# A change to a kernel

A Trainium2 kernel in Tile. Each change is traced through the code before it is run; then its result is given, and at the end why.

## The inputs

From the reference program:

~~~python
D_MODEL = 1024
BATCH = 1
SEQ = 1024
DEPTH = 2
HEAD_DIM = 64
A_Q_HEADS = 8
A_KV_HEADS = 2
A_GROUP = A_Q_HEADS // A_KV_HEADS
WINDOW = 128
BLOCK = 128
B_HEADS = 8
A_WIDTH = A_Q_HEADS * HEAD_DIM
A_KV_WIDTH = A_KV_HEADS * HEAD_DIM
B_WIDTH = B_HEADS * HEAD_DIM
ATTN_WIDTH = A_WIDTH + B_WIDTH
ATTN_SPLITS = (A_WIDTH, A_KV_WIDTH, A_KV_WIDTH, B_WIDTH, B_WIDTH, B_WIDTH, B_HEADS, ATTN_WIDTH)
ATTN_IN = sum(ATTN_SPLITS)
REL_BUCKETS = 32
REL_MAX_EXACT = 16
REL_MAX_DIST = 128
LRU_WIDTH = D_MODEL
LRU_BLOCKS = 8
LRU_BLOCK_W = LRU_WIDTH // LRU_BLOCKS
CONV_WIDTH = 4
LRU_C = 8.0
N_ATTN_LAYERS = (DEPTH + 1) // 2
N_LRU_LAYERS = DEPTH // 2
EPS = 1e-6
kernel_name = "hybrid_swa_fox_rglru_adaln"
_drawn_inputs = setup_inputs
def setup_inputs(seed: int = 0) -> dict:
    key = jax.random.key(seed)
    ks = jax.random.split(key, 22)
    nrm = lambda k, shape, s: jax.random.normal(k, shape, jnp.float32) * s
    a0 = jax.random.uniform(ks[19], (N_LRU_LAYERS, LRU_WIDTH), jnp.float32, 0.9, 0.999) ** (1.0 / LRU_C)
    return {
        "x": nrm(ks[0], (BATCH, SEQ, D_MODEL), 1.0),
        "c": nrm(ks[1], (BATCH, D_MODEL), 1.0),
        "rel_bias": nrm(ks[2], (REL_BUCKETS, A_Q_HEADS), 0.2),
        "norm_g": 1.0 + nrm(ks[3], (DEPTH, D_MODEL), 0.05),
        "ada_w": nrm(ks[4], (DEPTH, D_MODEL, 3 * D_MODEL), 0.3 * D_MODEL ** -0.5),
        "ada_b": nrm(ks[5], (DEPTH, 3 * D_MODEL), 0.02),
        "attn_w_in": nrm(ks[6], (N_ATTN_LAYERS, D_MODEL, ATTN_IN), D_MODEL ** -0.5),
        "attn_sinks": nrm(ks[7], (N_ATTN_LAYERS, A_Q_HEADS), 0.5),
        "attn_b_f": jax.random.uniform(ks[8], (N_ATTN_LAYERS, B_HEADS), jnp.float32, 1.0, 4.0),
        "attn_w_out": nrm(ks[9], (N_ATTN_LAYERS, ATTN_WIDTH, D_MODEL), ATTN_WIDTH ** -0.5),
        "lru_w_in": nrm(ks[10], (N_LRU_LAYERS, D_MODEL, 2 * LRU_WIDTH), D_MODEL ** -0.5),
        "lru_conv_w": nrm(ks[11], (N_LRU_LAYERS, CONV_WIDTH, LRU_WIDTH), CONV_WIDTH ** -0.5),
        "lru_conv_b": nrm(ks[12], (N_LRU_LAYERS, LRU_WIDTH), 0.02),
        "lru_w_a": nrm(ks[13], (N_LRU_LAYERS, LRU_BLOCKS, LRU_BLOCK_W, LRU_BLOCK_W), LRU_BLOCK_W ** -0.5),
        "lru_b_a": nrm(ks[14], (N_LRU_LAYERS, LRU_WIDTH), 0.02),
        "lru_w_x": nrm(ks[15], (N_LRU_LAYERS, LRU_BLOCKS, LRU_BLOCK_W, LRU_BLOCK_W), LRU_BLOCK_W ** -0.5),
        "lru_b_x": nrm(ks[16], (N_LRU_LAYERS, LRU_WIDTH), 0.02),
        "lru_lambda": jnp.log(a0) - jnp.log1p(-a0),
        "lru_w_out": nrm(ks[17], (N_LRU_LAYERS, LRU_WIDTH, D_MODEL), LRU_WIDTH ** -0.5),
        "final_g": 1.0 + nrm(ks[18], (D_MODEL,), 0.05),
    }
def setup_inputs(seed=0):
    import zlib
    import numpy as np
    out = dict(_drawn_inputs(seed))
    spreads = {}
    factors = {'rel_bias': 8.0,
     'norm_g': 7.075,
     'ada_b': 2.854,
     'attn_sinks': 200.0,
     'attn_b_f': 3.761,
     'lru_conv_b': 4.899,
     'lru_b_a': 42.905,
     'lru_b_x': 36.412}
    for name, (base, spread) in spreads.items():
        noise = np.random.default_rng([zlib.crc32(name.encode()), seed]).standard_normal(out[name].shape)
        drawn = base * np.exp(spread * noise) if base else spread * noise
        out[name] = __import__('jax').numpy.asarray(drawn.astype(out[name].dtype))
    for name, factor in factors.items():
        out[name] = (out[name] * factor).astype(out[name].dtype)
    return out
~~~

## The kernel

This version passes the check below. Parts that the changes do not touch are left out, as marked.

~~~python
import collections
import math
from contextlib import ExitStack, contextmanager, nullcontext
import numpy as np
import concourse.bass as bass
import concourse.tile as tile
from concourse import mybir
from concourse.masks import make_identity
from concourse._compat import with_exitstack
F32 = mybir.dt.float32
F32R = mybir.dt.float32r
AF = mybir.ActivationFunctionType
ALU = mybir.AluOpType
PSUM = bass.MemoryType.PSUM
WARM = 6
EARLY = 12
NS = 5
FIRST = 18
AHEAD = 4
RUN = 32
P = 128
S = 1024
D = 1024
KT = D // P
HALF = 512
NB = S // P
BIG = 3.0e38
EPS = 1e-6
C_C, C_G0, C_G1, C_FG = 0, 8, 16, 24
C_AB0, C_AB1 = 32, 56
C_CW, C_CB, C_BA, C_BX, C_LAM = 80, 112, 120, 128, 136
NCOL = 144
T_AK, T_AQ, T_GATE, T_BQ, T_BK, T_BV = 0, 1, 5, 13, 17, 21
def r32(ap):
    return ap.bitcast(F32)
# ... lines 36 to 59 left out
):
# ... lines 61 to 63 left out
        def __init__(self, name, engine):
            self.name, self.engine = name, engine
        def __getattr__(self, op):
            issue = getattr(self.engine, op)
            def traced(*args, **kw):
                ins = issue(*args, **kw)
                if self.name in ordered:
                    tc.keep_in_program_order(ins)
                return ins
            return traced
    @contextmanager
    def paced(name):
        ordered.add(name)
        yield
        ordered.discard(name)
    act, dve, gp = Queue("act", nc.scalar), Queue("dve", nc.vector), Queue("gp", nc.gpsimd)
    pe, sync = Queue("pe", nc.tensor), Queue("sync", nc.sync)
    ALL = {"act", "dve", "gp", "pe", "sync"}
    def copy(out, in_, scale=1.0):
        act.activation(out, in_, AF.Copy, scale=scale)
    def mul(eng, out, a, b):
        eng.tensor_tensor(out=out, in0=a, in1=b, op=ALU.mult)
    def add(eng, out, a, b):
        eng.tensor_tensor(out=out, in0=a, in1=b, op=ALU.add)
    def sub(eng, out, a, b):
        eng.tensor_tensor(out=out, in0=a, in1=b, op=ALU.subtract)
# ... lines 90 to 92 left out
    const = ctx.enter_context(tc.tile_pool(name="const", bufs=1))
    wp = ctx.enter_context(tc.tile_pool(name="wp", bufs=1))
    hl = ctx.enter_context(tc.tile_pool(name="hl", bufs=1))
    dram = ctx.enter_context(tc.tile_pool(name="dram", bufs=1, space=bass.MemoryType.DRAM))
    psA = ctx.enter_context(tc.tile_pool(name="psA", bufs=2, space=PSUM))
    psB = ctx.enter_context(tc.tile_pool(name="psB", bufs=2, space=PSUM))
    start = ctx.enter_context(ExitStack())
    psX = [start.enter_context(tc.tile_pool(name="psX", bufs=1, space=PSUM))]
    def ps_mm(name):
        return psA.tile([P, 512], F32, tag="mm", name=name)
    def ps_s(name):
        return psB.tile([P, 512], F32, tag="s", name=name)
    def ps_t(name):
        return psX[0].tile([P, 512], F32, tag="t", name=name)
    def hl_tile(slot, name, dt=F32R):
        return hl.tile([P, KT, HALF], dt, tag=f"hl{slot}", name=name)
    def ps_o(name):
        return psA.tile([P, 512], F32, tag="o", name=name)
    ident = const.tile([P, P], F32, name="ident")
    make_identity(nc, ident)
    ones = const.tile([P, P], F32, name="ones")
    gp.memset(ones, 1.0)
    tiny = const.tile([P, 1], F32, name="tiny")
    gp.memset(tiny, 1e-30)
    tiny2 = const.tile([P, 1], F32, name="tiny2")
    col = const.tile([P, NCOL], F32, name="col")
    sync.dma_start(col, cols)
    nsink = const.tile([P, 8], F32, name="nsink")
    bfb = const.tile([P, 8], F32, name="bfb")
    def log1p_exp_neg_abs(out, z, pool, shape, tag):
        n = [0]
        def t():
            n[0] += 1
            return pool.tile(shape, F32, tag=f"{tag}{n[0]}", name=f"{tag}{n[0]}", bufs=1)
# ... lines 127 to 136 left out
    cact = const.tile([P, KT], F32, name="cact")
    ce = const.tile([P, KT], F32, name="ce")
# ... lines 139 to 145 left out
    gyp = l0.enter_context(tc.tile_pool(name="gyp", bufs=2, reuse_waits="tile"))
    l0a = ctx.enter_context(ExitStack())
    at = l0a.enter_context(tc.tile_pool(name="at", bufs=2, reuse_waits="tile"))
    NP = 4
    BUFS = {"P": NP, "Q": 4, "KH": 3, "KL": 4, "yr": 1}
    def t4(tag, name, dt=F32, bufs=None):
        bufs = bufs or BUFS[tag]
        return at.tile([P, 1024], dt, tag=tag, name=name, bufs=bufs)
    xh = []
    for h in range(2):
        t = gyp.tile([P, KT, HALF], F32, tag="gy", name=f"x_{h}")
        xh.append(t)
    mm = pe.matmul
    def tp(out, in_):
        pe.transpose(out, in_, ident)
    mod = const.tile([P, 2, 24], F32, name="mod")
    gsc = const.tile([P, 2, KT], F32, name="gsc")
    crow = const.tile([P, S], F32, name="crow")
    def mod_dot(t, row, lay, j, initial):
        dve.tensor_tensor_reduce(
            out=t, in0=t, in1=row, op0=ALU.mult, op1=ALU.add, scale=1.0, scalar=initial,
            accum_out=mod[:, lay, j : j + 1],
        )
    def mod_first(c, part):
        j = 8 * part + c
        mod_dot(parts[c][part], crow_ps, 0, j, col[:, C_AB0 + j : C_AB0 + j + 1])
        if part:
            g = col[:, C_G0 + c : C_G0 + c + 1]
            act.activation(gsc[:, 0, c : c + 1], mod[:, 0, j : j + 1], AF.Identity, bias=g, scale=g)
    def scale_of(lay, k0, k1):
        g0 = C_G0 + 8 * lay
        dve.scalar_tensor_tensor(
            out=gsc[:, lay, k0:k1], in0=mod[:, lay, 8 + k0 : 8 + k1], scalar=1.0, in1=col[:, g0 + k0 : g0 + k1],
            op0=ALU.add, op1=ALU.mult,
        )
    def norm_sums(sq, w, name, ps=None):
        psq, steps = sum_steps(sq, w, name, ps)
        for f in steps:
            f()
        return psq
    def sum_steps(sq, w, name, ps=None):
        psq = (ps or ps_t)(f"psq_{name}")
        sq = sq if isinstance(sq, list) else [sq]
        def step(n, i):
            mm(
                psq[:, 2 * i : 2 * i + 2], sq[n][:, i * P : (i + 1) * P], ones[:, 0:2],
                start=(n == 0 and i == 0), stop=(n + 1 == len(sq) and i + 1 == w // P),
            )
        return psq, [lambda n=n, i=i: step(n, i) for n in range(len(sq)) for i in range(w // P)]
    def rstd_of(psq, w, pool, tags, name, ps=None):
        nt = w // P
        v, t = (psq[:, i * P : i * P + 2 * nt] for i in (1, 2))
        y = pool.tile([P, 8], F32, tag="ny", name=f"ny_{name}", bufs=2)[:, : 2 * nt]
# ... lines 199 to 204 left out
        vb = pool.tile([P, nt, P], F32, tag=tags[0], name=f"vb_{name}", bufs=2)
        dve.tensor_copy(vb, v.rearrange("p (i two) -> p i two", two=2)[:, :, 0:1].to_broadcast([P, nt, P]))
        def spread():
            prs = (ps or ps_t)(f"rs_{name}")
            for i in range(nt):
                tp(prs[:, i * P : (i + 1) * P], vb[:, i])
            if ps:
                return prs
            rs = pool.tile([P, w], F32, tag=tags[1], name=f"rsb_{name}", bufs=2)
            copy(rs, prs[:, :w])
            return rs, prs
        return spread
    def modulate_in(h, k, prs):
        x, b = xh[h][:, k], mod[:, 0, k : k + 1]
        dve.scalar_tensor_tensor(out=x, in0=prs, scalar=gsc[:, 0, k : k + 1], in1=x, op0=ALU.mult, op1=ALU.mult)
        act.activation(hh[h][:, k], x, AF.Identity, bias=b)
        act.activation(x, x, AF.Identity, bias=b)
        sub(gp, hlo[h][:, k], x, r32(hh[h][:, k]))
    def split(raw, hi, lo, eng=gp):
        copy(hi, raw)
        sub(eng, lo, raw, r32(hi))
    def load_w(src, shape, name):
        raw = wp.tile(shape, F32, tag="raw", name=f"raw_{name}", bufs=3)
        sync.dma_start(raw, src)
        return raw
    def split_w(src, shape, name):
        return split_raw(load_w(src, shape, name), shape, name)
    def split_raw(raw, shape, name):
        hi = wp.tile(shape, F32R, tag="whi", name=f"whi_{name}", bufs=4)
        lo = wp.tile(shape, F32R, tag="wlo", name=f"wlo_{name}", bufs=4)
        split(raw, hi, lo)
        return hi, lo
    def load_tile(src, name):
        parts = [split_w(src[:, 4 * i : 4 * i + 4], [P, 4, P], f"{name}_{i}") for i in range(2)]
        return [(parts[k // 4][0][:, k % 4], parts[k // 4][1][:, k % 4]) for k in range(KT)]
    def load_raw(src, name):
        return [(load_w(src[:, 4 * i : 4 * i + 4], [P, 4, P], f"{name}_{i}"), f"{name}_{i}") for i in range(2)]
    def half_of(raw):
        hi, lo = split_raw(raw[0], [P, 4, P], raw[1])
        return [(hi[:, k], lo[:, k]) for k in range(4)]
    pending = collections.deque()
    def gemm(ps, w, xhi, xlo, ks=range(KT), first=True, last=True):
        for k in ks:
            whi, wlo = w[k]
            for i, (a, b) in enumerate(((whi, xhi), (wlo, xhi), (whi, xlo))):
                mm(ps, a, b[:, k], start=(first and k == ks[0] and i == 0), stop=(last and k == ks[-1] and i == 2))
                if pending:
                    pending.popleft()()
    def gemm4(ps, w, xhi, xlo, ks=range(KT), last=True, low_x=False):
        steps = []
        for g in range(0, len(ks), 4):
            three = [[(w[k][0], xhi[:, k]), (w[k][1], xhi[:, k]), (w[k][0], xlo[:, k])] for k in ks[g : g + 4]]
            i, j = (1, 2) if low_x else (2, 1)
            steps += [t[m] for t in three for m in (0, i)] + [t[j] for t in three]
        for n, (a, b) in enumerate(steps):
            mm(ps, a, b, start=(n == 0), stop=(last and n + 1 == len(steps)))
            if pending:
                pending.popleft()()
    hh, hlo = [hl_tile(0, "hh_0")], [hl_tile(1, "hlo_0")]
    def proj(ti, name, use):
        w = load_tile(wt[ti], name)
        for h in range(2):
            ps = ps_mm(f"ps_{name}_{h}")
            gemm(ps, w, hh[h], hlo[h])
            use(h, ps)
    gy = [None, None]
    def use_gate(i, h, ps):
        sg = at.tile([P, HALF], F32, tag="pth", name=f"sg_{i}_{h}")
        act.activation(sg, ps, AF.Sigmoid)
        mul(dve, gy[h][:, i], ps, sg)
    wtags = iter(["KH"] * 3 + ["Q"] * 4 + ["KL"] * 2 + ["yr"])
    def start_tile(name):
        return t4(next(wtags), name, F32R)
# ... lines 278 to 280 left out
    def load_start(k):
        raws[k] = wp.tile([P, 4, P], F32, tag="whi", name=f"raws4_{k}", bufs=4)
        sync.dma_start(raws[k], wg4[:, k])
        if k % 4 == 0:
            rawb[k] = load_w(wg1[:, k : k + 4], [P, 4, P], f"raws1_{k}")
    def split_start(k):
        split(raws[k], *(t[:, k % 2] for t in four[k // 2]))
        if k % 4 == 0:
            split(rawb[k], *(t[:, k : k + 4] for t in one))
    def start_w(i, k):
        return tuple(t[:, k % 2, i] for t in four[k // 2]) if i < 4 else tuple(t[:, k] for t in one)
    def load_x(h):
        for k0, k1 in ((0, 2), (2, 4), (4, 6), (6, 7), (7, 8)):
            sync.dma_start(xh[h][:, k0:k1], xT[:, h, k0:k1])
    hl_ada = {}
    parts = {}
    def load_block(c):
        if c < 4:
            if c % 2 == 0:
                hl_ada[c // 2] = hl.tile([P, 2, 2, S], F32, tag=f"hl{2 + c // 2}", name=f"ada0_{c}")
            parts[c] = [hl_ada[c // 2][:, c % 2, i] for i in range(2)]
        elif c == 6:
            t = at.tile([P, 2, S], F32, tag="V", name=f"ada0_{c}")
# ... lines 304 to 309 left out
    def squares(h):
        x = xh[h]
        t = at.tile([P, 4, HALF], F32, tag="V", name=f"sq_{h}")
        sq = [t[:, i] for i in range(4)]
        sq += [at.tile([P, HALF], F32, tag=t, name=f"sq_{t}_{h}_{i}") for t in ("pth", "ptl") for i in range(2)]
# ... lines 315 to 328 left out
    vb8 = at.tile([P, KT, P], F32, tag="P", name="vb8", bufs=NP)
    gp.tensor_copy(vb8, cact.unsqueeze(2).to_broadcast([P, KT, P]))
    pw = ps_o("warm")
    def warm(n):
        for _ in range(n):
            mm(pw[:, :P], ones, ones, start=True, stop=True)
    warm(EARLY)
    crow_ps = psX[0].tile([P, S], F32, name="crow_ps")
# ... lines 337 to 350 left out
    def gate_w(i):
        return wt[T_GATE + i]
    def gate_raw(i):
        t = t4("P", f"raw_gate_{i}").rearrange("p (k e) -> p k e", k=KT)
        sync.dma_start(t, gate_w(i))
        return [(t[:, 4 * n : 4 * n + 4], f"gate_{i}_{n}") for n in range(2)]
    ws, graw = [[]], {}
    for c in range(KT):
# ... lines 359 to 365 left out
        if c == 3:
            graw[NS] = []
            for n in range(2):
                t = wp.tile([P, 4, P], F32, tag="wlo", name=f"raw_gate_{n}", bufs=4)
# ... lines 370 to 388 left out
    psX[0] = ctx.enter_context(tc.tile_pool(name="psT", bufs=2, space=PSUM))
    sync.dma_start(nsink, sinks.partition_broadcast(P))
    sync.dma_start(bfb, b_f.partition_broadcast(P))
    rbt = at.tile([32, 8], F32, tag="rbt", name="rbt", bufs=1)
    sync.dma_start(rbt, rel_bias)
    gy[0] = gyp.tile([P, KT, HALF], F32, tag="gy", name="gy_0")
    gy[1] = gyp.tile([P, KT, HALF], F32, tag="gy", name="gy_1")
    hh.append(hl_tile(2, "hh_1"))
    hlo.append(hl_tile(3, "hlo_1"))
    def gate_first(i):
        use_gate(i, 0, sps[i])
    ws.append(half_of(graw[NS + 1][0]) + half_of(graw[NS + 1][1]))
    kl7 = [t4("KL", f"ws7_{i}", F32R).rearrange("p (k e) -> p k e", k=KT) for i in range(2)]
    for i, (raw, _) in enumerate(graw[NS + 2]):
# ... lines 403 to 428 left out
    def fetch():
        while blocks and room[len(blocks[0])] < 3 - len(blocks[0]):
            u = blocks.popleft()
            n = len(u)
            room[n] += 1
            t = at.tile([P, 2, S], F32, tag="V", name=f"ada_{u[0]}") if n == 2 else t4("P", f"ada_{u[0]}").unsqueeze(1)
            sync.dma_start(t, ada[:, u[0] : u[0] + n])
            for i, m in enumerate(u):
                chunks[m] = t[:, i], n if i + 1 == n else 0
    def mod_row(t, m):
        lay, c0 = ((0, 16), (1, 0), (1, 8), (1, 16))[m // KT]
        j = c0 + m % KT
        ab = C_AB0 + 24 * lay + j
        mod_dot(t, crow, lay, j, col[:, ab : ab + 1])
    def mod_steps(n):
        for _ in range(n):
            t, n = chunks.pop(ndone[0])
            mod_row(t, ndone[0])
            ndone[0] += 1
            if n:
                room[n] -= 1
            fetch()
    NV = 264
    wvs, fraw = [], []
    def load_v(i):
        if i == 0:
            fraw.append(at.tile([P, KT, 8], F32, tag="sp5", name="wfr", bufs=1))
            sync.dma_start(fraw[0], wv[:, :, 128:136])
        return [load_w(wv[:, 4 * i : 4 * i + 4, c : c + P], [P, 4, P], f"wv_{i}_{c}") for c in (0, 136)]
    def split_v(i, raws):
        whi = at.tile([P, 4, NV], F32R, tag="KH", name=f"wvh_{i}", bufs=3)
        wlo = at.tile([P, 4, NV], F32R, tag="Q", name=f"wvl_{i}", bufs=4)
        split(fraw[0][:, 4 * i : 4 * i + 4], whi[:, :, 128:136], wlo[:, :, 128:136])
        for raw, c in zip(raws, (0, 136)):
            split(raw, whi[:, :, c : c + P], wlo[:, :, c : c + P])
        wvs.append((whi, wlo))
    fetch()
    oht = at.tile([32, 384], F32, tag="ptl", name="oht")
    sync.dma_start(oht, onehot)
    mrow = at.tile([8, 384], F32, tag="ptl", name="mrow")
# ... lines 469 to 475 left out
    rd = dram.tile([8, RUN, 384], F32, name="rd")
# ... lines 477 to 498 left out
    def vtile(name):
        return at.tile([P, NB, 2, P], F32R, tag="V", name=name, bufs=2)
    va, vb0 = vtile("va"), vtile("vb0")
    z = at.tile([P, NB + 1, 8], F32, tag="fz", name="fz", bufs=1)
# ... lines 503 to 521 left out
    lf = at.tile([P, NB + 1, 8], F32, tag="lf", name="lf", bufs=1)
    log1p_exp_neg_abs(lf, z, at, [P, NB + 1, 8], "sp")
    dve.scalar_tensor_tensor(out=lf, in0=z, scalar=0.0, in1=lf, op0=ALU.min, op1=ALU.subtract)
    sp, nsp = (const.tile([P, KT], F32, name=n) for n in ("sp", "nsp"))
    dve.tensor_scalar(out=nsp, in0=lf[:, NB], scalar1=8.0, scalar2=None, op0=ALU.mult)
    dve.tensor_scalar(out=sp, in0=lf[:, NB], scalar1=-8.0, scalar2=None, op0=ALU.mult)
    gd = dram.tile([8, NB, S], F32, name="gd")
# ... lines 529 to 557 left out
    def use_q(q, name):
        def use(h, ps):
            o = slice(h * HALF, (h + 1) * HALF)
            for hd, (a, b) in enumerate(((0, 64), (64, 0))):
                copy(q[hd][a : a + 64, o], ps[a : a + 64], scale=-0.125)
                dve.scalar_tensor_tensor(
                    out=q[hd][b : b + 64, o], in0=ps[a : a + 64], scalar=-0.125,
                    in1=r32(q[hd][a : a + 64, o]), op0=ALU.mult, op1=ALU.subtract,
                )
        return use
    def use_k(kh, kl):
        def use(h, ps):
            o = slice(h * HALF, (h + 1) * HALF)
            for hd, (a, b) in enumerate(((0, 64), (64, 0))):
                copy(kh[hd][a : a + 64, o], ps[a : a + 64])
                lo = kl[hd][a : a + 64, o]
                sub(dve, lo, ps[a : a + 64], r32(kh[hd][a : a + 64, o]))
                sync.dma_start(r32(kh[hd][b : b + 64, o]), r32(kh[hd][a : a + 64, o]))
                sync.dma_start(r32(kl[hd][b : b + 64, o]), r32(lo))
        return use
    def qtiles(name):
        return [t4("Q", f"{name}_{i}", F32R) for i in range(2)]
    def scores(ps, q, n, kh, kl, ks):
        nq = slice(n * P, (n + 1) * P)
        mm(ps, q[:, nq], kh[:, ks], start=True, stop=False)
        mm(ps, q[:, nq], kl[:, ks], start=False, stop=True)
    dripping = []
    def split_t(pt, w, name):
        hi = at.tile([P, HALF], F32R, tag="pth", name=f"pth_{name}")
        lo = at.tile([P, HALF], F32R, tag="ptl", name=f"ptl_{name}")
        with paced("act") if dripping else nullcontext():
            copy(hi[:, :w], pt[:, :w])
        sub(dve, lo[:, :w], pt[:, :w], r32(hi[:, :w]))
        return hi, lo
    def gather(o, y, hd, j):
        a, b = ((0, 64), (64, 0))[hd]
        tmp = at.tile([P, 2, P], F32, tag="tmp", name="tmp")
        copy(tmp[a : a + 64], o[b : b + 64])
        add(dve, y[a : a + 64, 2 * j : 2 * j + 2], o[a : a + 64], tmp[a : a + 64])
    def inverse(rs, n0, n, name):
        rs = rs[:, n0 : n0 + n]
        dve.reciprocal(rs, rs)
        rb = []
        for i in range(0, n, 2):
            rb.append(at.tile([P, 2, 2, 64], F32, tag="rb", name=f"rb_{name}_{i}"))
            gp.tensor_copy(rb[-1], rs[:, i : i + 2].unsqueeze(3).to_broadcast([P, 2, 2, 64]))
        return rb
    def spread_rb(pt, rb):
        for r in range(2 * len(rb)):
            tp(pt[:, r * P : (r + 1) * P], rb[r // 2][:, r % 2].rearrange("p a b -> p (a b)"))
    def finish(y, pt, ti, n0, n, eng=gp):
        h, off = n0 // 4, (n0 % 4) * P
        g = gy[h][:, ti, off : off + n * P]
        mul(dve, g, pt, g)
        mul(eng, g, g, y[:, n0 : n0 + n].rearrange("p a b -> p (a b)"))
    def heads_out(name):
        y = t4("yr", f"y_{name}", bufs=1).rearrange("p (n q) -> p n q", n=NB)
        rs = at.tile([P, NB, 2], F32, tag="rs", name=f"rs_{name}")
        return y, rs
    def unit_a(p, j, q, kh, kl, out):
        kv = p // 2
        box = {}
        def score(r):
            y, rs = out()
            if r == 0:
                box["pr"] = t4("P", f"pA_{p}_{j}").rearrange("p (r h k) -> p r h k", r=2, h=2)
                box["sk"] = at.tile([P, 2, 2], F32, tag="sk", name=f"skA_{p}_{j}")
# ... lines 625 to 628 left out
            mn = at.tile([P, 2], F32, tag="mn", name=f"mn{nm}")
            k0 = max(n - 1, 0) * P
            c0 = 0 if n else P
            for hd in range(2):
                scores(ps[:, hd * 256 : (hd + 1) * 256], q()[hd], n, kh[kv], kl[kv], slice(k0, k0 + 256))
            for hd in range(2):
                hx = 2 * p + hd
                sc = ps[:, hd * 256 : (hd + 1) * 256]
                dve.tensor_tensor_reduce(
                    out=pr_[:, r, hd, c0:256], in0=sc[:, 0 : 256 - c0], in1=bias[hx // 4][:, hx % 4, c0:256],
                    op0=ALU.add, op1=ALU.min, scale=1.0, scalar=nsink[:, hx : hx + 1],
                    accum_out=mn[:, hd : hd + 1],
                )
                act.activation(
                    pr_[:, r, hd, c0:256], pr_[:, r, hd, c0:256], AF.Exp, bias=mn[:, hd : hd + 1], scale=-1.0,
                    accum_out=rs[:, n, hd : hd + 1],
                )
            sub(gp, sk[:, r], mn, nsink[:, 2 * p : 2 * p + 2])
            if r:
                act.activation(sk, sk, AF.Exp)
                add(gp, rs[:, 2 * j : 2 * j + 2], rs[:, 2 * j : 2 * j + 2], sk)
        def turn(r):
            n = 2 * j + r
            nm = f"A_{p}_{n}"
            pt = ps_t(f"pt{nm}")
            f0 = 0 if n else 1
            for f in range(f0, 2):
                for hd in range(2):
                    i = (f - f0) * 2 + hd
                    tp(pt[:, i * P : (i + 1) * P], box["pr"][:, r, hd, f * P : (f + 1) * P])
            box[r] = split_t(pt, (2 - f0) * 256, nm)
            if r and j % 2:
                box["rb"] = inverse(out()[1], 2 * j - 2, 4, f"A_{p}_{j}")
        def product(r):
            n = 2 * j + r
            f0 = 0 if n else 1
            if r == 0:
                box["o"] = ps_o(f"oA_{p}_{j}")
            o = box["o"]
            for i, src in enumerate(box[r]):
                for f in range(f0, 2):
                    mm(
                        o[:, r * 256 : (r + 1) * 256], va[:, n - 1 + f, kv],
                        src[:, (f - f0) * 256 : (f - f0 + 1) * 256],
                        start=(f == f0 and i == 0), stop=(f == 1 and i == 1),
                    )
            if r:
                ov = o.rearrange("p (r h q) -> p r h q", r=2, h=2)
                for hd in range(2):
                    gather(ov[:, :, hd], out()[0], hd, j)
        def end():
            pt = ps_t(f"rbT_A_{p}_{j}")
            spread_rb(pt, box["rb"])
            finish(out()[0], pt, p, 2 * j - 2, 4, dve if j == 3 else gp)
        two = range(2)
        return {
            "S": [(0.43, lambda r=r: score(r)) for r in two],
            "T": [(0.43, lambda r=r: turn(r)) for r in two],
            "V": [(0.43, lambda r=r: product(r)) for r in two],
            "E": [(0.43, end)] * (j % 2),
            "P": 1,
        }
    def pieces(n):
        e = (n + 1) * P
        if e <= 512:
            return [(0, max(e, 256), e)]
        a = (e // P + 1) // 2 * P
        return [(0, a, a), (a, e, e)]
    def unit_b(p, hd, j, src, out):
        hx = 2 * p + hd
        prs, box = [], {}
        def score(r, i):
            q, kh, kl, v = src()
            y, rs = out()
            n = 2 * j + r
            e = (n + 1) * P
            nm = f"B_{hx}_{n}"
            if i == 0:
                pr_ = t4("P", f"p{nm}")
                prs.append(pr_)
                sync.dma_start(pr_[:, :e], gd[hx, n, :e].partition_broadcast(P))
                gp.affine_select(
                    out=pr_[:, n * P : e], in_=pr_[:, n * P : e], pattern=[[-1, P]], compare_op=ALU.is_ge,
                    fill=BIG, base=0, channel_multiplier=1,
                )
                box["mn"] = at.tile([P, 2], F32, tag="mn", name=f"mn{nm}")
            pr_, mn = prs[r], box["mn"]
            a, b, bu = pieces(n)[i]
            ps = ps_s(f"s{nm}_{i}")
            scores(ps[:, : b - a], q[hd], n, kh[hd], kl[hd], slice(a, b))
            dve.tensor_tensor_reduce(
                out=pr_[:, a:bu], in0=ps[:, : bu - a], in1=pr_[:, a:bu], op0=ALU.add, op1=ALU.min,
                scale=1.0, scalar=BIG if i == 0 else mn[:, 0:1], accum_out=mn[:, i : i + 1],
            )
            if i == len(pieces(n)) - 1:
                act.activation(
                    pr_[:, :e], pr_[:, :e], AF.Exp, bias=mn[:, i : i + 1], scale=-1.0,
                    accum_out=rs[:, n, hd : hd + 1],
                )
                if hd and r:
                    box["rb"] = inverse(rs, 2 * j, 2, f"B_{p}_{j}")
        def turn(mg):
            nm = f"B_{hx}_{j}_{mg}"
            pt = ps_t(f"pt{nm}")
            where, w = [], 0
            for m in (2 * mg, 2 * mg + 1):
                r0 = 1 if m == 2 * j + 1 else 0
                where.append((m, r0, w))
                for r in range(r0, 2):
                    tp(pt[:, w : w + P], prs[r][:, m * P : (m + 1) * P])
                    w += P
            box[mg] = (where, *split_t(pt, w, nm))
        def product(mg):
            v = src()[3]
            if mg == 0:
                box["o"] = ps_o(f"oB_{hx}_{j}")
                if hd:
                    spread_rb(box["o"][:, 256:512], box["rb"])
            o = box["o"]
            where, hi, lo = box.pop(mg)
            for i, t in enumerate((hi, lo)):
                for m, r0, w0 in where:
                    mm(
                        o[:, r0 * P : 256], v[:, m, hd], t[:, w0 : w0 + (2 - r0) * P],
                        start=(m == 0 and i == 0), stop=(m == 2 * j + 1 and i == 1),
                    )
            if mg == j:
                gather(o[:, 0:256].rearrange("p (r q) -> p r q", r=2), out()[0], hd, j)
                if hd:
                    finish(out()[0], o[:, 256:512], 4 + p, 2 * j, 2, dve if j == 3 else gp)
        return {
            "S": [
                (2 * max(b - a, 128) / 2400, lambda r=r, i=i: score(r, i))
                for r in range(2) for i, (a, b, _) in enumerate(pieces(2 * j + r))
            ],
            "T": [(0.43, lambda m=m: turn(m)) for m in range(j + 1)],
            "V": [(0.43 + 0.22 * (hd and m == 0), lambda m=m: product(m)) for m in range(j + 1)],
            "E": [],
            "P": 2,
        }
    def use_v(v, name):
        def use(h, ps):
            t = at.tile([P, HALF], F32, tag="tv", name=f"vt_{name}_{h}", bufs=1)
            copy(t, ps)
            def later():
                pt = ps_t(f"vT_{name}_{h}")
                for i in range(4):
                    tp(pt[:, i * P : (i + 1) * P], t[:, i * P : (i + 1) * P])
                for hd in range(2):
                    src = pt.rearrange("p (t h d) -> p t h d", t=4, h=2)[:, :, hd]
                    o = v[:, 4 * h : 4 * h + 4, hd]
                    copy(o[:, :, 0:64], src)
                    sub(dve, o[:, :, 64:128], src, r32(o[:, :, 0:64]))
            return later
        return use
    MM = 512 / 2400
    late, drip = [], collections.deque()
    def fill(jobs, ahead=lambda: None):
        jobs = list(jobs)
        ws = {0: jobs[0][0]()}
        for n, (_, ks, xs, use) in enumerate(jobs):
            if n + 1 < len(jobs):
                ws[n + 1] = jobs[n + 1][0]()
            else:
                ahead()
            w = ws.pop(n)
            for h, (xhi, xlo) in xs().items():
                ps = ps_mm(f"ps_fill_{h}")
                cnt = 0
                for k in ks:
                    whi, wlo = w[k]
                    for i, (a, b) in enumerate(((whi, xhi), (wlo, xhi), (whi, xlo))):
                        mm(ps, a, b[:, k], start=(k == ks[0] and i == 0), stop=(k == ks[-1] and i == 2))
                        cnt += 1
                        if late and cnt == 9:
                            late.pop()()
                        if drip and cnt % 8 == 0:
                            with paced("act"):
                                drip.popleft()()
                        yield MM
                x = use(h, ps)
                if x:
                    late.append(x)
    def both():
        return {h: (hh[h], hlo[h]) for h in range(2)}
    def lazy(make):
        got = []
        def get():
            if not got:
                got.append(make())
            return got[0]
        return get
    def job(ti, name, use):
        return (lazy(lambda: load_tile(wt[ti], name)), range(KT), both, use)
    kha = [t4("KH", f"kha_{i}", F32R) for i in range(2)]
    kla = [t4("KL", f"kla_{i}", F32R) for i in range(2)]
    def q_job(ti, name):
        q = lazy(lambda: qtiles(name))
        return q, job(ti, name, lambda h, ps: use_q(q(), name)(h, ps))
    def b_jobs(p):
        q, jq = q_job(T_BQ + p, f"bq_{p}")
        kh = lazy(lambda: [t4("KH", f"khb_{p}_{i}", F32R) for i in range(2)])
        kl = lazy(lambda: [t4("KL", f"klb_{p}_{i}", F32R) for i in range(2)])
        jk = job(T_BK + p, f"bk_{p}", lambda h, ps: use_k(kh(), kl())(h, ps))
        if p == 0:
            return (lambda: (q(), kh(), kl(), vb0)), [jk, jq]
        v = lazy(lambda: vtile(f"vb{p}"))
        jv = job(T_BV + p - 1, f"bv_{p}", lambda h, ps: use_v(v(), f"bv_{p}")(h, ps))
        return (lambda: (q(), kh(), kl(), v())), [jq, jv, jk]
    units, starts, jobs = [], [], []
    for p in range(4):
        q, jq = q_job(T_AQ + p, f"aq_{p}")
        jobs.append([jq] if p else [job(T_AK, "ak", use_k(kha, kla)), jq])
        starts.append(len(units))
        out = lazy(lambda p=p: heads_out(f"A_{p}"))
        units += [unit_a(p, j, q, kha, kla, out) for j in range(4)]
    for p in range(4):
        src, js = b_jobs(p)
        jobs.append(js)
        starts.append(len(units))
        out = lazy(lambda p=p: heads_out(f"B_{p}"))
        units += [unit_b(p, hd, j, src, out) for hd in range(2) for j in range(4)]
    GAP_T, GAP_V, GAP_P = 1, 2, 1
    slots, first_slot = [], {}
    si = ti_ = 0
    sdone, tdone = {}, {}
    s_left, t_left = list(units[0]["S"]), None
    due = collections.defaultdict(list)
    k = 0
    while ti_ < len(units) or any(x >= k for x in due):
        slot = list(due.pop(k, []))
        if ti_ < len(units) and ti_ in sdone and k > sdone[ti_] + GAP_T:
            u = units[ti_]
            if t_left is None:
                t_left = list(zip(u["T"], u["V"]))
            t, v = t_left.pop(0)
            slot.append(t)
            due[k + GAP_V].append(v)
            if not t_left:
                tdone[ti_] = k
                for e in u["E"]:
                    due[k + GAP_V + 1].append(e)
                t_left = None
                ti_ += 1
        if si < len(units):
            held = sum(u["P"] for n, u in enumerate(units[: si + 1]) if n not in tdone or tdone[n] + GAP_P >= k)
            if held <= NP:
                first_slot.setdefault(si, k)
                slot.append(s_left.pop(0))
                if not s_left:
                    sdone[si] = k
                    si += 1
                    s_left = list(units[si]["S"]) if si < len(units) else []
        slots.append(slot)
        k += 1
    def weave(slots, gen, total, first=0):
        cost = [sum(c for c, _ in s) for s in slots]
        left = total - sum(next(gen) for _ in range(first))
        for i, slot in enumerate(slots):
            rest = sorted(cost[i:])
            level, acc = 0.0, 0.0
            for n, c in enumerate(rest):
                level = (left + acc + c) / (n + 1)
                acc += c
                if n + 1 == len(rest) or level <= rest[n + 1]:
                    break
            give = max(level - cost[i], 0.0)
            left -= give
            part = give / max(len(slot), 1)
            for _, f in slot:
                f()
                budget[0] += part
                while budget[0] > 0 and gen is not None:
                    c = next(gen, None)
                    if c is None:
                        gen = None
                        break
                    budget[0] -= c
        if gen is not None:
            for _ in gen:
                pass
    budget = [0.0]
    ordered.add("pe")
    def total(js):
        return sum(len(ks) * 3 * len(list(xs())) * MM for _, ks, xs, _ in js)
    for n, _ in enumerate(fill(jobs[0], jobs[1][0][0])):
        if n == 48:
            decay()
        elif n == 60:
            scale_of(1, 0, KT)
    LEAD = 2
    cuts = [0] + [first_slot[s] - LEAD for s in starts[1:]]
    yh, yl = [], []
    class Parts:
        def __init__(self, tiles):
            self.tiles = [t.rearrange("p (k s) -> p k s", k=2) for t in tiles]
        def __getitem__(self, i):
            return self.tiles[i[1] // 2][:, i[1] % 2]
    def split_act(ti, h):
        if h == len(yh):
            yh.append(hl_tile(3 * h, f"yh_{h}"))
            if h:
                tags = ("Q", "Q", "KH", "KL")
                yl.append(Parts([t4(t, f"yl_1_{i}", F32R) for i, t in enumerate(tags)]))
            else:
                yl.append(hl_tile(1, "yl_0"))
        copy(yh[h][:, ti], gy[h][:, ti])
        sub(dve if ti % 2 and h else gp, yl[h][:, ti], gy[h][:, ti], r32(yh[h][:, ti]))
    def then_split(jq, jv, jk):
        weights, ks, xs, use = jk
        def use_and_split(h, ps):
            use(h, ps)
            if h == 0:
                drip.extend(lambda ti=ti: split_act(ti, 0) for ti in range(KT - 2))
        def part(h):
            return (*jv[:2], lambda: {h: (hh[h], hlo[h])}, jv[3])
        return [jq, part(0), (weights, ks, xs, use_and_split), part(1)]
    def residual(xn, ps, lay, e):
        dve.scalar_tensor_tensor(
            out=xn, in0=ps, scalar=mod[:, lay, 16 + e : 17 + e], in1=xn, op0=ALU.mult, op1=ALU.add
        )
    x1, w7, wo = [], [], []
    def use_o0(e):
        def use(h, ps):
            residual(x1[0][:, e], ps, 0, e)
            with paced("act"):
                if e:
                    split_act(e - 1, 1)
            if e == 4:
                w7.append(at.tile([P, 2, KT, P], F32R, tag="V", name="w7"))
                for i in range(2):
                    es = slice(4 * i, 4 * i + 4)
                    raw = at.tile([P, 4, P], F32, tag="tv", name=f"w7raw_{i}", bufs=1)
                    sync.dma_start(raw, wo0.rearrange("e p k c -> p e k c")[:, es, KT - 1])
                    split(raw, w7[0][:, 0, es], w7[0][:, 1, es])
        return use
    def o0_job(e):
        def weights():
            with paced("act"):
                return load_tile(wo0[e], f"o0a_{e}")
        return (lazy(weights), range(KT - 1), lambda: {0: (yh[0], yl[0])}, use_o0(e))
    o0 = [o0_job(e) for e in range(KT)]
    jobs.append(o0)
    jobs[7] = then_split(*jobs[7])
    for i in range(7):
        dripping[:] = [1] * (i == 6)
        weave(slots[cuts[i] : cuts[i + 1]], fill(jobs[i + 1], jobs[i + 2][0][0]), total(jobs[i + 1]), 0 if i else FIRST)
    dripping.clear()
    def square_sum(sqa, xn, e, pool, name, tag="sq"):
        if e == 0:
            act.activation(sqa, xn, AF.Square)
        else:
            sq = pool.tile([P, xn.shape[-1]], F32, tag=tag, name=f"sq_{name}_{e}", bufs=2)
            act.activation(sq, xn, AF.Square)
            add(dve, sqa, sqa, sq)
    x1.append(hl_tile(2, "x1_0", F32))
    for e in range(KT):
        sync.dma_start(x1[0][:, e], xT[:, 0, e])
    split_act(KT - 2, 0)
    def load_o0c(e):
        if e < KT:
            wo.append(load_tile(wo0[e], f"o0c_{e}"))
    weave(slots[cuts[7] :], fill(o0, lambda: load_o0c(0)), total(o0))
    split_act(KT - 1, 0)
    x1d = dram.tile([P, 2, KT, HALF], F32, name="x1d")
    x1.append(Parts([t4("P", f"x1_1_{i}") for i in range(4)]))
    h1h, h1l = [], []
    sqt = [t4("KH", f"sqs_{i}").rearrange("p (h s) -> p h s", h=2) for i in range(2)]
    sqa, sq7 = ([t[:, h] for h in range(2)] for t in sqt)
    def end_o0(h, e, ps):
        x = x1[h][:, e]
        residual(x, ps, 0, e)
        sync.dma_start(x1d[:, h, e], x)
        if h == 0 or e + 1 < KT:
            square_sum(sqa[h], x, e, at, f"o0_{h}", "pth")
        else:
            act.activation(sq7[h], x, AF.Square)
    class Chain:
        def __init__(self, h, slots):
            self.h, self.slots = h, slots
        def sums(self):
            h = self.h
            self.psq, steps = sum_steps([sqa[h], sq7[h]][: 1 + h], HALF, f"n1_{h}")
            pending.extend(steps)
            pending.append(self.root)
        def root(self):
            self.back = rstd_of(self.psq, HALF, at, ("ptl", "pth"), f"n1_{self.h}", ps_t)
        def spread(self):
            self.prs = self.back()
            self.hi, self.lo = (hl_tile(self.slots[i], f"h1{'hl'[i]}_{self.h}") for i in range(2))
            h1h.append(self.hi)
            h1l.append(self.lo)
        def pair(self, k0):
            for k in (k0, k0 + 1):
                x, hi, lo = (t[:, k] for t in (x1[self.h], self.hi, self.lo))
                b = mod[:, 1, k : k + 1]
                y = ps_s(f"xs_{self.h}_{k}") if k == k0 else x
                dve.scalar_tensor_tensor(
                    out=y, in0=self.prs, scalar=gsc[:, 1, k : k + 1], in1=x, op0=ALU.mult, op1=ALU.mult
                )
                act.activation(hi, y, AF.Identity, bias=b)
                if k == k0:
                    dve.scalar_tensor_tensor(out=lo, in0=y, scalar=b, in1=r32(hi), op0=ALU.add, op1=ALU.subtract)
                else:
                    act.activation(x, x, AF.Identity, bias=b)
                    sub(gp, lo, x, r32(hi))
        def end(self):
            self.spread()
            for k in range(0, KT, 2):
                self.pair(k)
    chains = [Chain(0, (0, 1)), Chain(1, (2, 3))]
    turn = [0]
    def ps_1(name):
        turn[0] += 1
        return (ps_mm, ps_o)[turn[0] % 2](name)
    def products_of(ps, w, xhi, xlo, parts):
        for k in range(KT):
            gemm(ps, w, xhi, xlo, [k], first=(k == 0), last=(k == KT - 1))
            if k in parts:
                parts[k]()
    def o0b(e):
        ps = (ps_s, ps_t)[e % 2](f"ps_o0b_{e}")
        gemm(ps, {KT - 1: (w7[0][:, 0, e], w7[0][:, 1, e])}, yh[0], yl[0], range(KT - 1, KT))
        end_o0(0, e, ps)
    def both_o0b():
        o0b(KT - 2)
        split_act(KT - 1, 1)
        o0b(KT - 1)
    for e in range(KT):
# ... lines 1058 to 1060 left out
        if e == 0:
            parts = {k: lambda k=k: o0b(k) for k in range(KT - 2)}
            parts[KT - 2] = both_o0b
        elif e == 1:
            parts = {5: chains[0].sums}
        elif e == 2:
            parts = {3: chains[0].spread, 5: lambda: chains[0].pair(0)}
        elif e == 3:
            parts = {k: lambda k=k: chains[0].pair(k) for k in (2, 4, 6)}
        ps = ps_1(f"ps_o0c_{e}")
        products_of(ps, wo[e], yh[1], yl[1], parts)
# ... lines 1072 to 1074 left out
    def proj1(ti, name, h, w, ps=None, parts={}):
        ps = ps or ps_1(f"ps_{name}_{h}")
        if parts:
            products_of(ps, w, h1h[h], h1l[h], parts)
        else:
            gemm4(ps, w, h1h[h], h1l[h], low_x=(name in ("lx_0", "lx_1")))
        return ps
# ... lines 1082 to 1088 left out
    y1p = ctx.enter_context(tc.tile_pool(name="y1p", bufs=1, reuse_waits="tile"))
    rp = l1.enter_context(tc.tile_pool(name="rp", bufs=1, reuse_waits="tile"))
    y1h = y1p.tile([P, KT, S], F32R, name="y1h")
    y1l = y1p.tile([P, KT, S], F32R, name="y1l")
# ... lines 1093 to 1098 left out
    def load_next():
        if halves:
            src, i, name = halves.popleft()
            raws.append((load_w(src[:, 4 * i : 4 * i + 4], [P, 4, P], f"{name}_{i}"), f"{name}_{i}"))
    def split_next():
        w = []
        for _ in range(2):
            w += half_of(raws.popleft())
            load_next()
        ready.append(w)
    wout, wr, w0, wrs_out = [], [], [], []
    def split_out(e, engs=(gp, gp), parts=(0, 1)):
        n = e - 1
        if n % 4 == 0 and 0 in parts:
            wr[:] = [hl.tile([P, 4, KT, P], F32R, tag=f"hl{n // 4 * 2 + i}", name=f"wo1_{e}_{i}") for i in range(2)]
            wrs_out.append(list(wr))
        for c in parts:
            split(raws.popleft()[0], *(t[:, n % 4, 4 * c : 4 * c + 4] for t in wr), engs[c])
            load_next()
        if 1 in parts:
            wout.append([(wr[0][:, n % 4, k], wr[1][:, n % 4, k]) for k in range(KT)])
    late_rows = {}
    def load_row(c):
        if c < KT:
            late_rows[c] = rt("mod", c, bufs=2)
            sync.dma_start(late_rows[c], ada[:, 24 + c])
    def mod_late(c):
        mod_row(late_rows.pop(c), 24 + c)
    def rt(tag, c, dt=F32, w=S, bufs=1):
        return rp.tile([P, w], dt, tag=tag, name=f"{tag}_r{c}", bufs=bufs)
    def half(h):
        return slice(h * HALF, (h + 1) * HALF)
    def at_c(c0, c):
        return col[:, c0 + c : c0 + c + 1]
# ... lines 1133 to 1140 left out
        def taps():
            for j in range(3):
                d = 3 - j
                parts = [(xc[:, o + d : o + HALF], ps[:, 0 : HALF - d])] + [(xc[:, o : o + d], xts[c][:, 3 - d : 3])] * h
                for out, src in parts:
                    dve.scalar_tensor_tensor(
                        out=out, in0=src, scalar=at_c(C_CW + 8 * j, c), in1=out, op0=ALU.mult, op1=ALU.add
                    )
        return taps
    def split_xc(c, hs=slice(0, S)):
        if c not in split_x:
            split_x[c] = rt("xch", c, F32R), rt("xcl", c, F32R)
        hi, lo = split_x[c]
        copy(hi[:, hs], xcs[c][:, hs])
        sub(dve, lo[:, hs], xcs[c][:, hs], r32(hi[:, hs]))
    def load_r(c):
        wrs[c] = {}
        for src, t in ((wa, "r"), (wx, "i")):
            raw = rt("wr", c, w=P, bufs=2)
            sync.dma_start(raw, src[:, c])
            wrs[c][t] = raw, rt("wrh", c, F32R, w=P, bufs=2), rt("wrl", c, F32R, w=P, bufs=2)
    def split_r(c):
        for raw, hi, lo in wrs[c].values():
            copy(hi, raw)
            sub(gp, lo, raw, r32(hi))
    def gates(c):
        out = {}
        for t, ps_ in (("r", ps_s), ("i", ps_t)):
            _, whi, wlo = wrs[c][t]
            xch, xcl = split_x[c]
            out[t] = [ps_(f"ps{t}_{c}_{h}") for h in range(2)]
            for h, ps in enumerate(out[t]):
                for i, (a, b) in enumerate(((whi, xch), (wlo, xch), (whi, xcl))):
                    mm(ps, a, b[:, half(h)], start=(i == 0), stop=(i == 2))
        return out
    def gate_s(c, h):
        sg = sgs[c, h] = rp.tile([P, HALF], F32, tag="sg", name=f"sg_r{c}_{h}", bufs=4)
        act.activation(sg, lgs[c, h], AF.Sigmoid)
        mul(dve, sg, lgs[c, h], sg)
    def gate_a(c, h, eng=gp):
        mul(eng, sgs[c, h], sgs[c, h], hss[c][:, half(h)])
    def gate_b(c, h, eng=gp):
        sg = sgs.pop((c, h))
        copy(y1h[:, c, half(h)], sg)
        sub(eng, y1l[:, c, half(h)], sg, r32(y1h[:, c, half(h)]))
# ... lines 1186 to 1201 left out
    def sig_ri(c, ps):
        r, i_ = rt("r", c), rt("i", c)
        for o, t, cb in ((r, "r", C_BA), (i_, "i", C_BX)):
            for h in range(2):
                act.activation(o[:, half(h)], ps[t][h], AF.Sigmoid, bias=at_c(cb, c))
        return r, i_
# ... lines 1208 to 1318 left out
    xp = ctx.enter_context(tc.tile_pool(name="xp1", bufs=2, reuse_waits="tile"))
    norms = []
    def end_norm(xn, psq, t0, tw):
        for e in range(KT):
            act.activation(xn[:, e], xn[:, e], AF.Copy, scale=col[:, C_FG + e : C_FG + e + 1])
        rs, prs = rstd_of(psq, tw, xp, ("vb", "rsb"), f"n2_{t0}")()
        for e in range(KT):
            mul(*((gp, xn[:, e], xn[:, e], rs) if e % 4 == 3 else (dve, xn[:, e], xn[:, e], prs[:, :tw])))
            if e % 2:
                sync.dma_start(outT[:, e - 1 : e + 1, t0 : t0 + tw], xn[:, e - 1 : e + 1])
    def gate_rows():
        ps = ps_s("gate_rows")[0:KT, 0:P]
        tp(ps, mod[:, 1, 16:24])
        rows = xp.tile([KT, P], F32, tag="grows", name="grows", bufs=1)
        copy(rows, ps)
        dgate = dram.tile([KT, P], F32, name="dgate")
        sync.dma_start(dgate[0 : KT - 1], rows[1:KT])
        sync.dma_start(dgate[KT - 1 : KT], rows[0:1])
        sync.dma_start(grow, dgate.rearrange("e p -> (e p)").partition_broadcast(P))
    def x1_steps():
        def step(b, g, i, box=[]):
            if i == 0:
                box[:] = [(ps_s, ps_t)[g](f"x1t_{b}_{g}")]
            tp(box[0][:, i * P : (i + 1) * P], xl[:, (4 * g + i + 1) % KT, b * P : (b + 1) * P])
            if i == 3:
                copy(x1t[:, b, 512 * g : 512 * g + 512], box[0])
        return [lambda b=b, g=g, i=i: step(b, g, i) for b in range(2) for g in range(2) for i in range(4)]
    for t0, tw in ((0, 512), (512, 256)):
        h, o = t0 // HALF, t0 % HALF
        ts = slice(t0, t0 + tw)
        xn = xp.tile([P, KT, tw], F32, tag=f"xn{tw}", name=f"x2_{t0}", bufs=1)
        sqa = xp.tile([P, tw], F32, tag="sqa", name=f"sqa2_{t0}")
        for e in range(KT):
            sync.dma_start(xn[:, e], x1d[:, h, e, o : o + tw])
        if t0:
            grow, gfrow = (xp.tile([P, S], F32, tag=n, name=n, bufs=1) for n in ("grow", "gfrow"))
            sync.dma_start(gfrow, fgrow.partition_broadcast(P))
            pending.append(gate_rows)
            xl = xp.tile([P, KT, 256], F32, tag="xl", name="x2_768", bufs=1)
            sync.dma_start(xl, x1d[:, 1, :, 256:512])
            x1t = xp.tile([P, 2, S], F32, tag="x1t", name="x1t", bufs=1)
# ... lines 1360 to 1394 left out
    for b in range(2):
        tok = slice(768 + b * P, 768 + (b + 1) * P)
        u, xo = xl.rearrange("p (b e) t -> p b (e t)", b=2)[:, b], x1t[:, b]
        ss = xp.tile([P, 8], F32, tag="ss", name=f"ss_{b}")
        parts = ((0, 512), (512, 512)) if b == 0 else ((0, 512), (512, 256), (768, 256))
        for i, (o, w) in enumerate(parts):
# ... lines 1401 to 1415 left out
            sq = xp.tile([P, 512], F32, tag="sq", name=f"sqt_{b}_{i}", bufs=2)
# ... lines 1417 to 1440 left out
def _buckets(n):
    n = np.arange(n, dtype=np.int32)
    nf = np.maximum(n, 1).astype(np.float32)
    large = 16 + (np.log(nf / np.float32(16)) / np.float32(math.log(128 / 16)) * np.float32(16)).astype(np.int32)
    return np.where(n < 16, n, np.minimum(large, 31))
def layouts(inputs):
    f = {k: np.asarray(v) for k, v in inputs.items()}
    def kt(w):
        return w.reshape(KT, P, -1).transpose(1, 0, 2)
    def tiles(w):
        k = kt(w)
        return k.reshape(P, KT, -1, P).transpose(2, 0, 1, 3)
    def colv(v):
        return v.reshape(-1, P).T
# ... lines 1455 to 1488 left out
def kernel(**inputs):
# ... lines 1490 to 1493 left out
    args = [
        nc.dram_tensor(f"in_{n}_dram", a.shape, mybir.dt.from_np(a.dtype), kind="ExternalInput").ap()
        for n, a in arrays.items()
    ]
    out = nc.dram_tensor("out_0_dram", (S * D,), F32, kind="ExternalOutput").ap()
# ... lines 1499 to 1507 left out
~~~

## The check

Each version is built for the chip and then run in the instruction-level simulator with its race detector on. The run must end, and the outputs must be finite and agree with the reference within bounds. A version can fail by a data race, a semaphore race, a deadlock, NaN or inf, wrong values, a read of memory that it has not written, or a refusal by the build. The simulator fills memory that was never written with NaN and refuses most reads of bytes that still belong to an earlier tile. Tile gives a tile its slot at its first write; tiles of one tag take their slots in the order in which the code first writes them, while other ready work may be reordered; a deadlock over slots is found when the kernel is built.

## Change 1, to the kernel above

~~~diff
--- before.py
+++ after.py
@@ -834,7 +834,7 @@
             return (lambda: (q(), kh(), kl(), vb0)), [jk, jq]
         v = lazy(lambda: vtile(f"vb{p}"))
         jv = job(T_BV + p - 1, f"bv_{p}", lambda h, ps: use_v(v(), f"bv_{p}")(h, ps))
-        return (lambda: (q(), kh(), kl(), v())), [jq, jv, jk]
+        return (lambda: (q(), kh(), kl(), v())), [jq, jv, jk] if p == 3 else [jk, jv, jq]
     units, starts, jobs = [], [], []
     for p in range(4):
         q, jq = q_job(T_AQ + p, f"aq_{p}")
~~~

### Trace

1. The only hunk is the last return of `b_jobs`. For p = 1 and 2 the job order changes from q, v, k to k, v, q; p = 3 keeps q, v, k. p = 0 returns earlier and is unaffected. No shape changes. What moves is the time of first writes in tags KH (3 slots), KL (4) and Q (4), and which job uses each `ps_mm` bank (psA tag "mm", 2 slots).

2. Who reads the list by position? `def then_split(jq, jv, jk)` is called only as `jobs[7] = then_split(*jobs[7])`, which is B pair 3. That list keeps its order. `jobs[i + 2][0][0]` calls the first job's lazy weight loader, and every job has one, so the unpacking and the prefetch both close.

3. When do the changed lists run? `weave(slots[cuts[i] : cuts[i + 1]], fill(jobs[i + 1], ...))` puts jobs[5] (p = 1) under the units of B pair 0 at i = 4, and jobs[6] under pair 1 at i = 5. Each list has 3 jobs × 2 halves × 24 matmuls = 144 matmuls, or 30.7 us by `MM`.

4. KH slots at i = 4. The order of first writes is kha_0, kha_1, khb_0_0, khb_0_1, khb_1_0, khb_1_1. khb_0_0 takes the third slot and khb_0_1 takes kha_0's, since `kv = p // 2` retires kha_0 after A pair 1. khb_1_0 takes kha_1's slot, free once A pair 3's scores are done. khb_1_1 then needs khb_0_0 or khb_0_1 to be released. khb_0_0 is read by `scores(..., kh[hd], ...)` for hd = 0 through unit j = 3; khb_0_1 is read later still, by hd = 1.

5. When is khb_1_1 first written now? `use_k` at h = 0 runs `copy(kh[hd][a : a + 64, o], ps[a : a + 64])` for hd = 0 and hd = 1, so both tiles are first written after fill matmul 24. In the old order this came after matmul 120.

6. Can the fill run ahead while that copy waits? Half h = 0 uses one "mm" bank and h = 1 the other. The copy into khb_1_1 still has to read the first bank, so that bank stays held. Matmul 49, the first of the v job, needs a third "mm" tile and therefore the release of one of the two banks, and the second stays held too, since `use_k` at h = 1 also copies from it into khb_1_1. PE is pinned by `ordered.add("pe")`, so no later score can pass matmul 49. The question is whether every hd = 0 score of pair 0 precedes matmul 49.

7. Slot table by hand, with k0 the first score slot of unit 16 and a limit of 4 held. Unit 16 (j = 0) has 2 score pieces at k0, k0+1 and its turn at k0+3. Unit 17 scores at k0+2, k0+3 and turns at k0+5, k0+6. Unit 18 needs unit 16's turn plus the gap, so it scores at k0+5..k0+8 and turns at k0+10..k0+12. Unit 19 (j = 3, hd = 0) has four pieces at k0+9..k0+12. The hd = 1 units follow, and unit 24 first scores near k0+30. With `LEAD = 2` the weave spans about 30 slots, and the last hd = 0 score sits in slot 15 of them.

8. Fill pace. Slot costs total roughly 25 us (scores about 8, turns and products about 17), so the level is about (30.7 + 25) / 30, or 1.86 us. Ten slots amount to 18.6 us less about 8 us of unit work, leaving about 10.5 us of fill; 48 matmuls take 10.24 us. Matmul 49 therefore falls near k0+7 or k0+8. By the end of k0+11 the fill would have had about 15 us. Unit 19's scores come after matmul 49 by a margin of several slots, far more than the rounding in this sum.

9. The cycle: matmul 49 waits for an "mm" bank; both banks wait for copies into khb_1_1; the copies wait for khb_0_0's slot; the slot waits for unit 19's scores; those stand behind matmul 49 on PE. Reordering on ScalarE or VectorE breaks no link. The Trainium skill's TensorE page lets only LDWEIGHTS be pulled ahead, with matmuls in program order, so hardware would not dissolve it either.

10. Remaining tags. KL has four slots, so klb_1_0 and klb_1_1 take kla's slots. Q is written later than before, and V keeps its middle place, with vb1 taking va's slot. None of these adds a wait. At i = 5 the KH pattern repeats: khb_2_1 needs khb_1_0 while pair 1's hd = 0 is unfinished.

11. Weighing: no race or unwritten read was found, because waits on slots guard every reuse. The cycle of step 9 rests on the fixed PE order, and its margin in step 8 is comfortable. The forecast is a deadlock over KH and the "mm" banks, most likely found when the kernel is built.

Verdict before the run: it deadlocks (chance of passing: 5 in 100).

### Result

The version deadlocked.

~~~text
DeadlockException: Deadlock detected!
Tile x1_0_5078 (needed by I-5079, InstDMACopy from kernel.py::69) is waiting for a slot of tag 'hl2' of pool 'hl' (bufs=1); all of that tag's slots are held by hh_1_513.
Tile khb_1_1_2959 (needed by I-2966, InstActivation from kernel.py::69) is waiting for a slot of tag 'KH' of pool 'at' (bufs=3); all of that tag's slots are held by khb_0_0_2424, khb_0_1_2425, khb_1_0_2958.
Tile pB_1_0_3216 (needed by I-3217, InstDMACopy from kernel.py::69) is waiting for a slot of tag 'P' of pool 'at' (bufs=4); all of that tag's slots are held by pB_0_4_3001, pB_0_5_3049, pB_0_6_3107, pB_0_7_3150.
Tile ps_fill_0_3088 (needed by I-3089, InstMatmult from kernel.py::69) is waiting for a slot of tag 'mm' of pool 'psA' (bufs=2); all of that tag's slots are held by ps_fill_0_2757, ps_fill_1_2970.
Tile whi_bk_2_0_3311 (needed by I-3313, InstActivation from kernel.py::69) is waiting for a slot of tag 'whi' of pool 'wp' (bufs=4); all of that tag's slots are held by whi_bq_1_0_3078, whi_bq_1_1_3084, whi_bv_1_0_2747, whi_bv_1_1_2753.
Tile raw_bv_2_1_3564 (needed by I-3565, InstDMACopy from kernel.py::69) is waiting for a slot of tag 'raw' of pool 'wp' (bufs=3); all of that tag's slots are held by raw_bk_2_0_3309, raw_bk_2_1_3315, raw_bv_2_0_3558.
If the tiles on a line above must be live at the same time, raise bufs= for their tag or give some of them another tag.
  line 1499, in kernel: with tile.TileContext(nc, schedule_with_timeline_sim=True) as tc:
~~~

## Trying a fix

Step 9 found it: khb_1_1_2959 waits for KH, held by khb_0_0_2424, khb_0_1_2425 and khb_1_0_2958; ps_fill_0_3088 waits for mm, held by ps_fill_0_2757 and ps_fill_1_2970. The k job must start later; moving v before it still leaves k ahead of q.

~~~diff
--- before.py
+++ after.py
@@ -835,5 +835,5 @@
         v = lazy(lambda: vtile(f"vb{p}"))
         jv = job(T_BV + p - 1, f"bv_{p}", lambda h, ps: use_v(v(), f"bv_{p}")(h, ps))
-        return (lambda: (q(), kh(), kl(), v())), [jq, jv, jk] if p == 3 else [jk, jv, jq]
+        return (lambda: (q(), kh(), kl(), v())), [jq, jv, jk] if p == 3 else [jv, jk, jq]
     units, starts, jobs = [], [], []
     for p in range(4):
~~~

The KH copies now follow fill matmul 72, and the bank they hold is needed at matmul 97. By the slot table, the last hd = 0 score falls near matmul 68 for p = 1 and 75 for p = 2, leaving over 20 matmuls. The new risk is tag V: its first transpose comes at matmul 33, about when vb0's last product is issued, but the second "t" bank is not taken until 57. No tile grows. Chance of passing: 88 in 100.

The patched version passed the check.

The run confirms that v, k, q builds and passes, though not on a chip; the slot arithmetic and its margins were not measured, nor was p = 1 or p = 2 tried alone. The patch cures the fault by order and gives up k's first place, while q stays last. In "the second "t" bank is not taken until 57" the true fact is that `turn` takes tiles of that tag too; matmul 57 brings only the v job's second one.

## Why change 1 failed

The rule that decides the case comes from the code and the message: a slot is held until its tile's last access has run, here by a reader on PE, and `ordered.add("pe")` keeps that reader behind every matmul queued before it. A first write that needs the slot while it holds a PSUM bank must therefore not face a demand for that bank ahead of the reader. Before the change `[jq, jv, jk]` protected these lines, since khb_1_1 was first written after fill matmul 120.

On a chip. The build stops while the instructions are being ordered, so no program exists and nothing reaches a chip.

The trace in hindsight. The forecast was right. Step 6, closed by step 9, decided it.

Step 7 is false in "Unit 17 scores at k0+2, k0+3": unit 15's turns end at k0+2, so it is still held through k0+3, and 1 + 2 + 2 = 5 exceeds NP = 4. Unit 17 scores at k0+4, k0+5 and turns at k0+7, k0+8. Likewise "k0+5..k0+8" for unit 18 should be k0+6..k0+9, with turns at k0+11..k0+13, and "k0+9..k0+12" for unit 19 should be k0+10..k0+13. Counted from one, the last hd = 0 score is then in slot 16 of the weave. These later scores leave the finding intact.

Step 8's pace was an estimate and ran early. By the printed costs the weave's first ten slots hold nearly 10 us of unit work, not "about 8 us", so matmul 49 falls near k0+9, and the fill by the end of k0+11 is near 13 us, not 15. The margin is about one slot to unit 19's first score and four to its last. Step 10's repeat at i = 5 was not run in that order: the build stopped at khb_1_1, and the patched version has v before k there.

To carry over. When jobs that fill a pinned PE queue are reordered, find the first write of each scarce-slot tile, then check that the old tile's last reader is queued before the matmul that needs the PSUM bank held by that write.
